# A change to a kernel

A Trainium2 kernel in raw Bass. Each change is traced through the code before it is run; then its result is given, and at the end why.

## The inputs

From the reference program:

~~~python
D_MODEL = 1024
BATCH = 1
SEQ = 512
DEPTH = 2
EPS = 1e-6
HEAD_DIM = 64
BRANCH_W = 512
N_BRANCH = 4
HG_HEADS = 8
HG_DK = 64
HG_DV = 64
HG_CHUNK = 64
MLA_HEADS = 8
MLA_Q_RANK = 256
MLA_KV_RANK = 128
MLA_NOPE = 64
MLA_ROPE = 32
MLA_V = 64
ROPE_BASE = 10000.0
MAX_POS_OFFSET = 4096
DIFF_HEADS = 4
DIFF_QK = 64
DIFF_V = 128
SWA_Q_HEADS = 8
SWA_KV_HEADS = 2
SWA_WINDOW = 128
Q_BLOCK = 128
N_EXPERTS = 16
N_GROUPS = 4
TOP_K = 2
D_FF_EXPERT = 256
IN_SPLITS = (
    HG_HEADS * HG_DK, HG_HEADS * HG_DK, HG_HEADS * HG_DV, HG_HEADS * HG_DV,
    MLA_Q_RANK, MLA_KV_RANK, MLA_ROPE,
    DIFF_HEADS * 2 * DIFF_QK, DIFF_HEADS * 2 * DIFF_QK, DIFF_HEADS * DIFF_V,
    SWA_Q_HEADS * HEAD_DIM, SWA_KV_HEADS * HEAD_DIM, SWA_KV_HEADS * HEAD_DIM,
    N_BRANCH * D_MODEL,
)
N_IN = sum(IN_SPLITS)
SPLIT_POINTS = tuple(sum(IN_SPLITS[:i + 1]) for i in range(len(IN_SPLITS) - 1))
kernel_name = 'hybrid_gated_hgrn2_mla_diff_swa_moe'
~~~

The reference program's inputs, by name, type and shape:

~~~text
x: float32 [1, 512, 1024]
c: float32 [1, 1024]
positions: int32 [1, 512]
ada_w: float32 [2, 1024, 6144]
ada_b: float32 [2, 6144]
norm_mix: float32 [2, 1024]
norm_ffn: float32 [2, 1024]
w_in: float32 [2, 1024, 8864]
hg_lb_logits: float32 [2, 512]
hg_onorm: float32 [2, 64]
mla_q_norm: float32 [2, 256]
mla_kv_norm: float32 [2, 128]
mla_w_uq: float32 [2, 256, 768]
mla_w_ukv: float32 [2, 128, 1024]
mla_qk_norm: float32 [2, 2, 96]
diff_qk_norm: float32 [2, 2, 64]
diff_lam: float32 [2, 4, 64]
diff_onorm: float32 [2, 128]
swa_qk_norm: float32 [2, 2, 64]
swa_sinks: float32 [2, 8]
w_branch: float32 [2, 4, 512, 1024]
w_out: float32 [2, 1024, 1024]
router_w: float32 [1024, 16]
router_bias: float32 [16]
moe_w_gate: float32 [2, 16, 1024, 256]
moe_w_up: float32 [2, 16, 1024, 256]
moe_w_down: float32 [2, 16, 256, 1024]
~~~

## The kernel

This version passes the check below. Parts that the changes do not touch are left out, as marked.

~~~python
import math
from contextlib import ExitStack, contextmanager
import numpy as np
import concourse.bass as bass
from concourse import mybir
from concourse.alu_op_type import AluOpType as ALU
F32, F32R, I32 = mybir.dt.float32, mybir.dt.float32r, mybir.dt.int32
ACT = mybir.ActivationFunctionType
AX = mybir.AxisListType.X
P = 128
D, S, DEPTH = 1024, 512, 2
NT, NC = S // P, D // P
EPS = 1e-6
HEADS, HD = 8, 64
QR, KVR, NOPE, ROPE = 256, 128, 64, 32
# ... lines 16 to 18 left out
BW, NB = 512, 4
NE, NG, FF = 16, 4, 256
PER = NE // NG
SLOT = 2048
RING = 4
GATES = 32
GATE_SLOTS = {"hgrn": 5, "mla": 2, "diff": 5, "swa": 4}
FIRST_GATE = {"hgrn": 0, "mla": 10, "diff": 14, "swa": 24}
LEVELS = 7
# ... lines 28 to 43 left out
ROW_AT = {}
# ... lines 45 to 51 left out
        self.eng, self.name, self.rate = eng, name, rate
        self.count, self.frames = {}, []
    def value(self, kind, sem, less=0):
        key = kind, sem.name
        v, fixed = None, self.count.get(key, 0) + (sem.name.rstrip("0123456789") in PRIMED) - less
        path = ()
        for loop, i, before in self.frames:
# ... lines 59 to 67 left out
    def mark(self, sem, n=1):
        key = "seen", sem.name
        self.count[key] = self.count.get(key, 0) + n
    def next(self, sem, n=1):
        self.mark(sem, n)
        return self.value("seen", sem)
    def so_far(self, sem):
        return self.value("seen", sem)
    def gives(self, sem, n=1):
        key = "sent", sem.name
        self.count[key] = self.count.get(key, 0) + n
        return n
    def given(self, sem, less=0):
        return self.value("sent", sem, less)
# ... lines 82 to 89 left out
        for key, c in done.items():
            self.rate[self.name, path, key] = c
            self.count[key] = self.count.get(key, 0) + c * n
class Sweep:
# ... lines 94 to 100 left out
    def first(self, n):
# ... lines 102 to 104 left out
    def banks(self, n):
        return (6, 7) if self.kind == "diff" else (6 + n % 2,)
    def blocks(self, n):
        t = self.tile(n)
# ... lines 109 to 121 stand in the diff
    return [("ada", 4 * s + u + i) for i in range(2)]
RING_ORDER = ([("ada", n) for n in range(8)] + [(c, u) for c in ("hf", "hq", "hi", "hg") for u in range(2)]
# ... lines 124 to 132 stand in the diff
    n, j = divmod(l * len(RING_ORDER) + RING_ORDER.index(key), RING)
    return j, n
# ... lines 135 to 141 left out
def quarters(per, starts):
    at = {}
    for n, key in starts.items():
# ... lines 145 to 160 left out
def strewn(lag):
    units = NT * (LEVELS + 1)
    at = {}
    for i, key in enumerate([("gate", 1), ("gate", 2), ("gate", 3), ("gate", 4), ("c", 0), ("c", 1)]):
# ... lines 165 to 168 left out
def build(nc, a, out, rate):
    with ExitStack() as ctx:
# ... lines 171 to 176 left out
        ring = sb("ring", RING, SLOT)
        WH = sb("WH", 2, SLOT)
        X = sb("X", NC, S)
        H = sb("H", NC, S)
        M16 = sb("M16", 4096)
        Y = sb("Y", NB, NT, S)
        TM = sb("TM", NT, 1024)
        CM = sb("CM", NT, 416)
        DQK = sb("DQK", NT, 1024)
# ... lines 186 to 188 left out
        ident = sb("ident", P)
# ... lines 190 to 192 left out
        lmask = sb("lmask", LEVELS, P)
# ... lines 194 to 219 left out
        done = sb("done", 4)
# ... lines 221 to 245 left out
        ps = ctx.enter_context(nc.psum_tensor("ps", [P, 8, 512], F32))
        def signal(name):
            return ctx.enter_context(nc.semaphore(name))
        def signals(name, n=2):
            return [signal(f"{name}{i}") for i in range(n)]
        filled, emptied, handed = (signals(n, 8) for n in ("filled", "emptied", "handed"))
        slot_loaded, slot_used = (signals(n, RING) for n in ("slot_loaded", "slot_used"))
# ... lines 253 to 257 left out
        (rows_gathered, rows_used, turned, turn_copied, gate_up_done, hidden_ready, down_done,
         y_ready, y_stored, mixed, mixed_turned) = (signals(n) for n in (
# ... lines 260 to 272 stand in the diff
         h_copied, h_stored,
# ... lines 274 to 280 stand in the diff
             "normed", "gained", "rowmax_ready", "probs_ready", "x_ready",
             "h_copied", "h_stored", "routed", "expert_used", "silu_ready", "hidden_turned",
             "hidden_copied", "first_scaled", "mixed_used", "scaled", "summed", "act_high", "act_ready"))
        waited = signal("waited")
        h_dram = nc.dram_tensor("h_rows", (S, D), F32).ap()
        gate_dram = nc.dram_tensor("gate_logits", (GATES // 4, P, 4, S), F32).ap()
        x_dram = nc.dram_tensor("x_cols", (P, NC * S), F32).ap()
        y_dram = nc.dram_tensor("y_rows", (2 * S, D), F32).ap()
        block = ctx.enter_context(nc.Block())
        def row(name, lo=0, n=None):
            at, w = ROW_AT[name]
# ... lines 292 to 294 left out
        def bank3(b, k, n):
            return ps[:, b, 0:k * n].rearrange("p (k n) -> p k n", k=k)
        def tt(t):
            return slice(t * P, (t + 1) * P)
        def heads(ap, n):
            return ap.rearrange("p (h d) -> p h d", h=n)
        def flat(ap):
            return ap.rearrange("p a b -> p (a b)")
        def spread(ap, n):
# ... lines 304 to 309 stand in the diff
        xin = M16[:, :].rearrange("p (t d) -> p t d", t=NT)
        hgQ, hgB, hgK = M3[:, 0:4], M3[:, 4:8], Y[:, 2]
        hgO = Y[:, 3]
        hgE = [Y[:, 0, i] for i in range(2)]
        hgQs = [Y[:, 0, 2 + i] for i in range(2)]
        hgKs = [Y[:, 1, i] for i in range(2)]
        hgQin = [Y[:, 1, 2 + i] for i in range(2)]
        attnT = [[heads(DQK[:, i, h * S:(h + 1) * S], NT) for h in range(2)] for i in range(2)]
# ... lines 318 to 339 left out
        low = [rounded("ring", j * SLOT, SLOT) for j in range(RING)]
        Hc, Mc = ([x[:, k] for k in range(NC)] for x in (H, M3))
        M_r = chunks(rounded("M16", 0, NC * S))
        gates_out = {"hgrn": [sqkv[:, i * S:(i + 1) * S] for i in range(2)]}
# ... lines 344 to 349 stand in the diff
        w_ukv = [flat(Y[:, 1])[:, 1536:2048], SC[:, 5]]
        experts = ([flat(Y[:, b]) for b in range(NB)] + [ring[:, j] for j in range(RING)]
                   + [flat(x[:, 2 * i:2 * i + 2]) for x in (TM, DQK) for i in range(2)])
        h_tok = [sqkv[:, t * D:(t + 1) * D] for t in range(3)] + [flat(DVt[:, :, :])[:, 0:D]]
# ... lines 354 to 366 left out
        acc = spare[:, 0:D], sc[:, 4 * S:]
# ... lines 368 to 371 left out
        def norm_of(step, t):
            if step == "hg_norm":
                return hgO[:, t], SC[:, 0], HEADS, HD
            if step == "c_norm":
                w, at = ((QR, 0), (KVR, QR))[t]
# ... lines 377 to 385 left out
        def _(eng):
            p = Program(eng, "sp", rate)
            def alone():
                eng.sem_inc(waited, 1)
# ... lines 390 to 394 left out
            due = {}
            def gate_store(n):
                kind = max((k for k in FIRST_GATE if FIRST_GATE[k] <= n), key=FIRST_GATE.get)
                eng.wait_ge(gates_copied, p.next(gates_copied))
                alone()
                eng.dma_start(gate_dram[n // 4, :, n % 4], gates_out[kind][n % 2]).then_inc(
                    gates_stored[n % 2], p.gives(gates_stored[n % 2], 16))
            def load(key, parts):
                j, n = ring_place(l, key)
                for c in due.pop(n * RING + j - RING, ()):
                    gate_store(c)
                eng.wait_ge(slot_used[j], n + 1)
                alone()
                for dst, src in parts(j):
                    eng.dma_start(dst, src).then_inc(slot_loaded[j], p.gives(slot_loaded[j], 16))
            def layer(name, i):
                ap = a[name][bass.ds(i, 1)]
                return ap.rearrange("a b c -> (a b) c") if len(ap.shape) == 3 else ap
            def cols(w, c0, n):
                def parts(j):
                    src = w.rearrange("(k p) n -> p k n", p=P)
                    dst = ring[:, j, 0:NC * n].rearrange("p (k n) -> p k n", k=NC)
                    for h in range(4):
                        yield dst[:, 2 * h:2 * h + 2], src[:, 2 * h:2 * h + 2, bass.ds(c0, n)]
                return parts
            for l in range(DEPTH):
                eng.wait_ge(params_used, p.so_far(params_used))
                p.mark(params_used)
                for name, w in ROWS:
                    src = a[name][bass.ds(l, 1)]
                    if len(src.shape) == 3:
                        src = src.rearrange("a b c -> a (b c)")
                    eng.dma_start(row(name), src.partition_broadcast(P).rearrange("p a w -> p (a w)")).then_inc(
                        params_loaded, p.gives(params_loaded, 16))
                for lo, name, n in ((0, "ada_b", 48), (48, "norm_mix", NC), (56, "norm_ffn", NC)):
                    eng.dma_start(pcols[lo:lo + n, :],
                                         a[name][bass.ds(l, 1)].rearrange("a (k p) -> (a k) p", p=P)).then_inc(
                        params_loaded, p.gives(params_loaded, 16))
                w_in = layer("w_in", l)
                def branch(q):
                    def parts(j):
                        src = a["w_branch"][bass.ds(l, 1), q % NB].rearrange("a (k p) n -> p (a k) n", p=P)
# ... lines 437 to 442 stand in the diff
                    if key == ("c", 2):
                        eng.wait_ge(stage_done, p.next(stage_done))
# ... lines 445 to 475 stand in the diff
                        if kind == "gate":
                            j, n = ring_place(l, key)
                            due[n * RING + j] = (2 * i, 2 * i + 1)
                        load(key, cols(w_in, COL[FIRST[kind]] + i * 256, KVR + ROPE if kind == "ckv" else 256))
# ... lines 480 to 486 left out
                eng.wait_ge(stage_done, p.next(stage_done))
# ... lines 488 to 514 left out
        def _(eng):
# ... lines 516 to 518 left out
            def alone():
                eng.sem_inc(waited, 1)
            owed = []
            def later(sem):
                owed.append(sem)
# ... lines 524 to 526 left out
            def mm(o, lhsT, rhs, start=True, stop=True, last=False, transpose=False):
                if transpose:
                    ins = nc.tensor.transpose(o, lhsT, rhs)
                else:
                    ins = nc.tensor.matmul(o, lhsT, rhs, start=start, stop=stop)
                if owed and not last:
                    ins.then_inc(owed[0], p.gives(owed.pop(0)))
                return ins
            def turn(o, src, k=P, last=False):
# ... lines 536 to 644 left out
            held = {}
            def levels(pr):
# ... lines 647 to 656 left out
                for lv in range(LEVELS + 1):
# ... lines 658 to 664 left out
                    for hp in range(2):
                        free((lv % 2) * 4 + hp)
                    for c in range(NT):
                        for hp in range(2):
# ... lines 669 to 675 stand in the diff
                    if lv:
                        later(qk_used[i])
                    gates("hgrn", pr * (LEVELS + 1) + lv, NT * (LEVELS + 1))
                    if lv == 4:
# ... lines 680 to 687 left out
            def chunk_outputs(pr):
# ... lines 689 to 693 left out
                for c in range(NT):
# ... lines 695 to 697 left out
                    for h in range(2):
                        last = c == 3 and h == 1
                        ins = mm(o[:, h * HD:(h + 1) * HD], attnT[pr % 2][h][:, c], TM[:, c, pr * P + h * HD:pr * P + (h + 1) * HD], c == 0, c == 0 or h == 1, last=last)
                        if last:
                            ins.then_inc(filled[b], p.gives(filled[b]))
                            p.mark(emptied[b])
# ... lines 704 to 710 stand in the diff
                        last = k == 1
                        ins = mm(bank(f, 384), cT[:, k, tt(t)], w_uq[:, k, f * 384:(f + 1) * 384], k == 0, k == 1, last=last)
# ... lines 713 to 715 left out
                for f in range(2):
                    free(6 + f)
                    mm(bank(6 + f), cT[:, 2, tt(t)], w_ukv[f], last=True).then_inc(
# ... lines 719 to 790 left out
            def section(b, s=0):
# ... lines 792 to 855 left out
            for l in range(DEPTH):
# ... lines 857 to 881 left out
                later(stage_done)
                eng.wait_ge(gates_copied, p.next(gates_copied))
# ... lines 884 to 889 stand in the diff
                for g in range(2):
                    for br in range(NB):
                        wb, used = slot(("branch", g * NB + br))
                        wb = heads(wb, 4)
# ... lines 894 to 1067 left out
        def _(eng):
            p = Program(eng, "act", rate)
            def split_high(key, parts=None):
                j, n = ring_place(l, key)
                i, m = split_place(l, key)
                size, at = split_size(key), 0
                if parts is None or parts == 0:
                    eng.wait_ge(slot_loaded[j], 64 * (n + 1))
                    eng.wait_ge(split_used[i], m + 1)
                if parts is not None:
                    size, at = SLOT // 4, SLOT // 4 * parts
                act(high[i][:, at:at + size], ring[:, j, at:at + size], ACT.Copy).then_inc(
                    high_ready[i], p.gives(high_ready[i], 4 if parts is None else 1))
            def acts_high(src, dst, after=None):
                for x, y in zip(src, dst):
                    if after is not None:
                        eng.wait_ge(after, p.next(after))
                    act(y, x, ACT.Copy).then_inc(act_high, p.gives(act_high))
            for b in (2, 3, 6, 7):
                eng.sem_inc(emptied[b], 1)
                eng.sem_inc(handed[b], 1)
# ... lines 1089 to 1105 stand in the diff
            eng.wait_ge(scalar_step, p.given(scalar_step))
            act(lbw[:, 1], lbw[:, 1], ACT.Ln, bias=consts[:, 1:2]).then_inc(tables_ready, p.gives(tables_ready))
# ... lines 1108 to 1136 left out
            def shift(at, to, sem):
                for c in range(NC):
                    eng.wait_ge(scaled, p.next(scaled))
                    act(to[c], H[:, c], ACT.Identity, bias=mod[:, at + c:at + c + 1]).then_inc(sem, p.gives(sem))
# ... lines 1141 to 1185 left out
            def do(step_, i):
# ... lines 1187 to 1238 left out
                elif step_ == "swa_turn":
                    for t in range(NT):
                        eng.wait_ge(filled[2], p.next(filled[2]))
                        act(swaQ[:, :, tt(t)], bank3(2, 4, P), ACT.Copy).then_inc(
# ... lines 1243 to 1249 left out
            for l in range(DEPTH):
                exp_and_ln()
                eng.wait_ge(x_ready, p.so_far(x_ready))
                eng.dma_start(x_dram, flat(X[:, :, :])).then_inc(x_spilled, p.gives(x_spilled, 16))
                feature_norm()
                eng.wait_ge(lamsum_ready, p.next(lamsum_ready))
                act(lams[:, 2:4], lams[:, 0:2], ACT.Exp).then_inc(lamexp_ready, p.gives(lamexp_ready))
                for u in range(2):
                    split_high(("hf", u))
                eng.wait_ge(x_spilled, p.given(x_spilled))
                shift(0, H_hi, h_high)
                for u in range(2):
                    split_high(("hq", u))
                L, fb, kf = flat(hgO), flat(hgB), flat(hgK)
                eng.wait_ge(decay_step, p.next(decay_step))
                act(L, fb, ACT.Abs).then_inc(scalar_step, p.gives(scalar_step))
                eng.wait_ge(scalar_step, p.given(scalar_step))
                act(L, L, ACT.Exp, scale=-1.0).then_inc(scalar_step, p.gives(scalar_step))
                eng.wait_ge(scalar_step, p.given(scalar_step))
                act(L, L, ACT.Ln, bias=consts[:, 1:2]).then_inc(log_ready, p.gives(log_ready))
                eng.wait_ge(decay_step, p.next(decay_step))
                act(kf, kf, ACT.Exp).then_inc(k_ready, p.gives(k_ready))
                split_high(("hi", 0))
                eng.wait_ge(decay_step, p.next(decay_step))
                act(L, L, ACT.Abs).then_inc(scalar_step, p.gives(scalar_step))
                eng.wait_ge(scalar_step, p.given(scalar_step))
                act(L, L, ACT.Exp, scale=-1.0).then_inc(scalar_step, p.gives(scalar_step))
                eng.wait_ge(scalar_step, p.given(scalar_step))
                act(L, L, ACT.Ln, bias=consts[:, 1:2]).then_inc(log_ready, p.gives(log_ready))
# ... lines 1279 to 1286 left out
                for u in range(2):
                    for t in range(NT):
                        b = 2 + t % 2
                        eng.wait_ge(filled[b], p.next(filled[b]))
                        act(TM[:, t, 512 + u * 256:512 + (u + 1) * 256], bank(b, 256), ACT.Silu).then_inc(
# ... lines 1292 to 1300 left out
                for pr in range(4):
                    for j in range(9):
# ... lines 1303 to 1312 stand in the diff
                        else:
                            eng.wait_ge(ks_ready[i], p.so_far(ks_ready[i]))
                            eng.wait_ge(qs_ready[i], p.so_far(qs_ready[i]))
                            act(hgE[i], hgB[:, pr], ACT.Exp).then_inc(e_ready[i], p.gives(e_ready[i]))
                        if j == 3:
                            ends = heads(hgB[:, pr], NT)[:, :, P - 1]
                            act(edec[:, :], ends, ACT.Exp).then_inc(edec_ready, p.gives(edec_ready))
                            eng.wait_ge(filled[2], p.next(filled[2]))
                            act(KdT[pr % 2], bank3(2, 4, P), ACT.Copy).then_inc(emptied[2], p.gives(emptied[2]))
# ... lines 1322 to 1325 left out
                    if pr:
                        eng.wait_ge(filled[6 + (pr - 1) % 2], p.next(filled[6 + (pr - 1) % 2]))
                        act(hgO[:, :, tt(pr - 1)], bank3(6 + (pr - 1) % 2, 4, P), ACT.Copy).then_inc(
# ... lines 1329 to 1399 left out
                for t in range(NT):
                    eng.wait_ge(y_loaded[t], p.next(y_loaded[t], 16))
                    act(y_two[t][:, 0], y_two[t][:, 0], ACT.Copy, scale=weigh[:, 0, t:t + 1]).then_inc(
# ... lines 1403 to 1408 left out
            eng.wait_ge(out_stored, p.given(out_stored))
        @block.vector
        def _(eng):
            p = Program(eng, "dve", rate)
            def acts_low(src, dst, hi):
# ... lines 1414 to 1443 stand in the diff
                size, at = split_size(key), 0
                if parts is not None:
                    size, at = SLOT // 4, SLOT // 4 * parts
                eng.wait_ge(high_ready[i], 4 * m + (4 if parts is None else parts + 1))
# ... lines 1448 to 1451 left out
            def section(b, s):
                eng.wait_ge(filled[b], p.next(filled[b]))
                v.tensor_tensor(mod[:, bass.ds(s, NC)], bank(b, NC), colT[:, bass.ds(s, NC)], ALU.add).then_inc(
# ... lines 1455 to 1458 left out
            for sem in (params_used, x_ready):
                eng.sem_inc(sem, 1)
# ... lines 1461 to 1467 stand in the diff
            eng.wait_ge(vector_step, p.given(vector_step))
            v.scalar_tensor_tensor(out=lbw[:, 1], in0=lbw[:, 0], scalar=-1.0, in1=lbw[:, 0],
# ... lines 1470 to 1509 left out
            for i, sign in ((0, 1.0), (1, -1.0)):
# ... lines 1511 to 1514 left out
                v.scalar_tensor_tensor(out=dst, in0=dst, scalar=-1.0, in1=lbw[:, 1],
                                            op0=ALU.mult, op1=ALU.subtract).then_inc(
                    vector_step, p.gives(vector_step))
                eng.wait_ge(vector_step, p.given(vector_step))
            for c in range(NC):
                eng.wait_ge(filled[c % 2], p.next(filled[c % 2]))
                v.tensor_copy(X[:, c], bank(c % 2)).then_inc(
                    (handed if c == NC - 1 else emptied)[c % 2], p.gives((handed if c == NC - 1 else emptied)[c % 2]))
            def feature_norm(scale_at, norm_at, low=False):
# ... lines 1524 to 1531 left out
                        h_low(c - 1)
                if low:
                    h_low(NC - 1)
            def h_low(c):
                eng.wait_ge(h_high, p.next(h_high))
                v.scalar_tensor_tensor(out=H_lo[c], in0=H[:, c], scalar=mod[:, c:c + 1], in1=H_hi[c].bitcast(F32),
                                       op0=ALU.add, op1=ALU.subtract).then_inc(h_ready, p.gives(h_ready))
            def head_norm(x, tmp, n, d):
                x = x if len(x.shape) == 3 else heads(x, n)
                eng.wait_ge(squares_ready, p.next(squares_ready))
                tmp = tmp if len(tmp.shape) == 3 else heads(tmp, n)
# ... lines 1543 to 1545 left out
            def even_tiles(dst, n=256):
                for t in (0, 2):
                    eng.wait_ge(filled[t // 2], p.next(filled[t // 2]))
                    to = dst(t)
                    v.tensor_copy(to, bank(t // 2, n) if len(to.shape) == 2 else bank3(t // 2, 4, HD)).then_inc(
# ... lines 1551 to 1654 left out
            for l in range(DEPTH):
# ... lines 1656 to 1709 left out
                eng.wait_ge(log_ready, p.next(log_ready))
                for c in range(4):
                    v.scalar_tensor_tensor(out=hgK[:, c], in0=hgK[:, c], scalar=lbc[:, NT + c:NT + c + 1],
                                                  in1=hgO[:, c], op0=ALU.add, op1=ALU.subtract).then_inc(
# ... lines 1714 to 1718 left out
                v.tensor_tensor(flat(fb), flat(fb), flat(hgO), ALU.subtract).then_inc(
                    vector_step, p.gives(vector_step))
                eng.wait_ge(vector_step, p.given(vector_step))
                for c in range(4):
                    v.tensor_scalar(hgO[:, c], fb[:, c], -1.0, lbc[:, c:c + 1], ALU.mult, ALU.add).then_inc(
                        (decay_step if c == 3 else vector_step), p.gives((decay_step if c == 3 else vector_step)))
# ... lines 1725 to 1730 stand in the diff
                                                  in1=hgO[:, c], op0=ALU.max, op1=ALU.add).then_inc(
                        vector_step, p.gives(vector_step))
# ... lines 1733 to 1751 left out
                def decay(g):
                    pr, j = divmod(g, 9)
                    i = g % 2
                    if j == 8 or g == 36:
                        return
# ... lines 1757 to 1774 stand in the diff
                        alone()
# ... lines 1776 to 1783 stand in the diff
                    for j in range(9):
                        g = 9 * pr + j
                        i = g % 2
                        if j < 8:
                            decay(g + 1)
# ... lines 1789 to 1795 stand in the diff
                        else:
                            p.mark(e_ready[i])
# ... lines 1798 to 1828 left out
                held = None
                for g in range(2):
                    for br in range(NB):
                        q = g * NB + br
                        eng.wait_ge(gates_ready, p.next(gates_ready))
                        for j in range(4):
# ... lines 1835 to 1841 left out
                            else:
                                eng.wait_ge(added[j % 2], p.so_far(added[j % 2]))
                                p.mark(added[j % 2])
# ... lines 1845 to 1854 stand in the diff
                        v.memset(done[:, 2:3], 0.0).then_inc(gates_used, p.gives(gates_used))
                        if q == 0:
                            v.memset(done[:, 3:4], 0.0).then_inc(params_used, p.gives(params_used))
# ... lines 1858 to 1865 left out
                eng.wait_ge(x_back, p.next(x_back, 16))
                for c in range(NC):
                    i = c % 2
                    eng.wait_ge(filled[i], p.next(filled[i]))
                    v.scalar_tensor_tensor(out=X[:, c], in0=bank(i), scalar=mod[:, 2 * NC + c:2 * NC + c + 1],
                                                     in1=X[:, c], op0=ALU.mult, op1=ALU.add).then_inc(
# ... lines 1872 to 1959 left out
                rank, n_of, extra, upto, first = place_of[:, 1], *(counts[:, k] for k in range(4))
# ... lines 1961 to 2040 left out
        def _(eng):
# ... lines 2042 to 2044 left out
            def alone():
                eng.sem_inc(waited, 1)
# ... lines 2047 to 2064 left out
            for lv in range(LEVELS):
                h = 1 << lv
                n = P // (2 * h)
                up = lmask[:, lv].rearrange("p (n a h) -> p n a h", n=n, a=2)[:, :, 1]
# ... lines 2069 to 2151 left out
            for l in range(DEPTH):
                p.mark(handed[2])
                eng.wait_ge(rows_ready, p.next(rows_ready))
                alone()
                for pr in range(4):
                    for j in range(9):
# ... lines 2158 to 2161 left out
                            continue
                        eng.wait_ge(e_ready[i], p.next(e_ready[i]))
# ... lines 2164 to 2170 stand in the diff
                            p.mark(attn_used[pr % 2])
                            eng.tensor_tensor(hgQin[pr % 2], hgQ[:, pr], hgE[i], ALU.mult).then_inc(
# ... lines 2173 to 2244 left out
    for _ in range(2):
# ... lines 2246 to 2249 left out
~~~

## The check

Each version is built for the chip and then run in the instruction-level simulator with its race detector on. The run must end, and the outputs must be finite and agree with the reference within bounds. A version can fail by a data race, a semaphore race, a deadlock, NaN or inf, wrong values, a read of memory that it has not written, or a refusal by the build. The simulator fills memory that was never written with NaN and refuses most reads of bytes that still belong to an earlier tile. The race detector takes semaphore waits and drains, with what follows from them, as order. Queue order serves between TensorE's matmuls and transposes, except in the row-tile case below; on another engine it does not order a compute instruction's write after an earlier compute instruction's read, whatever the distance. It also counts as data races, when nothing orders them, two engines on one PSUM bank and 32-partition quadrant, reads included; two matmuls from different row tiles of one tiling mode into one bank and quadrant; and two Pool instructions in which different Q7 cores both read or both write the same 16 partitions, the cores being counted from each operand's start partition. A wait on an engine's compute instruction covers its earlier compute instructions. Most reads of SBUF or PSUM bytes last written under another tensor's name are refused, padding included.

## Change 1, to the kernel above

~~~diff
--- before.py
+++ after.py
@@ -109,13 +109,13 @@
         return list(range(max(t - 1, 0) if self.kind == "swa" else 0, t + 1))
 MLA, DIFF, SWA = Sweep("mla", HEADS), Sweep("diff", DH), Sweep("swa", HEADS)
 SCHEDULE = [("hg_norm", 0), ("c", 0), ("ada", 0), ("c", 1), ("hg_y", 0), ("c_norm", 0), ("ada", 1), ("c", 2),
-            ("section", 2), ("c_turn", 0), ("up", 0), ("c", 3), ("up", 1), ("turn", 0), ("c", 4),
-            ("up", 2), ("turn", 1), ("up", 3), ("turn", 2), ("ada", 2), ("c", 5), ("turn", 3),
+            ("c_turn", 0), ("up", 0), ("c", 3), ("up", 1), ("turn", 0), ("c", 4),
+            ("up", 2), ("turn", 1), ("up", 3), ("turn", 2), ("section", 2), ("ada", 2), ("c", 5), ("turn", 3),
             ("sweep", MLA), ("dif_norm", 0), ("d", 0), ("dif_norm", 1), ("ada", 3), ("d", 1), ("dif_norm", 2),
             ("d", 2), ("dif_norm", 3), ("mla_y", 0), ("swa_norm", 0), ("swa_norm", 1),
             ("swa_norm", 2), ("section", 3), ("swa_norm", 3), ("dif_turn", 0), ("swa_turn", 0),
             ("sweep", DIFF), ("dif_post", 0), ("sweep", SWA), ("dif_y", 0), ("swa_y", 0)]
-ADA_IN_MERGE = {0: 0, 1: 2, 3: 0, 4: 2}
+ADA_IN_MERGE = {0: 0, 1: 1, 3: 2, 4: 3}
 def gate_keys(kind):
     return [("gate", FIRST_GATE[kind] // 2 + i) for i in range(GATE_SLOTS[kind])]
 def ada_keys(s, u):
@@ -124,9 +124,8 @@
               + [("cq", 0), ("ckv", 0)] + gate_keys("hgrn")
               + [("c", 0), ("c", 1)] + ada_keys(2, 0) + [("c", 2), ("c", 3)] + ada_keys(2, 2)
               + [("c", 4), ("c", 5)] + ada_keys(3, 0) + gate_keys("mla")
-              + [("d", 0)] + ada_keys(3, 2) + [("d", 1), ("d", 2)] + gate_keys("diff") + gate_keys("swa")
-              + [key for q in range(2 * NB) for key in
-                 [("branch", q)] + (ada_keys(4 + q // 3, ADA_IN_MERGE[q]) if q in ADA_IN_MERGE else [])]
+              + [("d", 0), ("d", 1)] + ada_keys(3, 2) + [("d", 2)] + gate_keys("diff") + gate_keys("swa")
+              + [("branch", q) for q in range(2 * NB)]
               + [("out", u) for u in range(4)])
 SPLITS = [key for key in RING_ORDER if key[0] not in ("ada", "branch")]
 def ring_place(l, key):
@@ -260,13 +259,13 @@
              "rows_gathered", "rows_used", "turned", "turn_copied", "gate_up_done", "hidden_ready",
              "down_done", "y_ready", "y_stored", "mixed", "mixed_turned"))
         y_loaded = signals("y_loaded", NT)
-        (inputs_loaded, setup_loaded, params_loaded, out_stored) = (signal(n) for n in (
-            "inputs_loaded", "setup_loaded", "params_loaded", "out_stored"))
+        (inputs_loaded, setextra_loaded, params_loaded, out_stored) = (signal(n) for n in (
+            "inputs_loaded", "setextra_loaded", "params_loaded", "out_stored"))
         gates_stored, gates_loaded = signals("gates_stored"), signals("gates_loaded")
         vector_step, scalar_step, pool_step = (
             signal(n) for n in ("vector_step", "scalar_step", "pool_step"))
         (constants_ready, setup_ready, tables_ready, gates_done, gates_copied, gates_ready,
-         gates_used, stage_done, x_spilled, x_back, up_loaded,
+         gates_used, stage_done, x_spilled, x_back, extra_loaded,
          params_used, rows_ready, lamsum_ready, lamexp_ready, h_high, h_ready, decay_step, log_ready,
          k_ready, b_ready, qin_ready, edec_ready, squares_ready,
          sums_ready, rms_ready, normed, gained, rowmax_ready, probs_ready, x_ready,
@@ -274,7 +273,7 @@
          routed, expert_used, silu_ready, hidden_turned, hidden_copied, first_scaled, mixed_used,
          scaled, summed, act_high, act_ready) = (signal(n) for n in (
              "constants_ready", "setup_ready", "tables_ready", "gates_done", "gates_copied",
-             "gates_ready", "gates_used", "stage_done", "x_spilled", "x_back", "up_loaded",
+             "gates_ready", "gates_used", "stage_done", "x_spilled", "x_back", "extra_loaded",
              "params_used", "rows_ready", "lamsum_ready", "lamexp_ready", "h_high", "h_ready",
              "decay_step", "log_ready", "k_ready",
              "b_ready", "qin_ready", "edec_ready", "squares_ready", "sums_ready", "rms_ready",
@@ -304,6 +303,8 @@
             return ap.unsqueeze(2).to_broadcast([P, ap.shape[1], n])
         def repeat(ap, n):
             return ap.unsqueeze(1).to_broadcast([P, n, ap.shape[1]])
+        def half(ap, j, a):
+            return ap.rearrange("p (n a h) -> p n a h", a=2, h=1 << j >> 1)[:, :, a]
         def pick(ap, i):
             return ap[:, bass.ds(i, 1)].rearrange("p a s -> p (a s)")
         M3 = M16[:, :].rearrange("p (c s) -> p c s", c=NC)
@@ -344,6 +345,7 @@
         gates_out["mla"] = gates_out["diff"] = gates_out["swa"] = [
             flat(CM[:, :, :])[:, i * S:(i + 1) * S] for i in range(2)]
         gates_in = [flat(DVt[:, :, :]), sqkv[:, 0:4 * S]]
+        late_ada = [flat(x[:, 2 * i:2 * i + 2]) for x in (TM, DQK) for i in range(2)]
         act_hi = chunks(rounded("H", 0, NC * S))
         H_hi, H_lo = chunks(rounded("X", 0, NC * S)), act_hi
         w_uq = flat(Y[:, 1])[:, 0:1536].rearrange("p (k n) -> p k n", k=2)
@@ -437,6 +439,15 @@
                         for h in range(4):
                             yield ring[:, j, h * 512:(h + 1) * 512], src[:, h, bass.ds(q // NB * 512, 512)]
                     return parts
+                def gate_load(q):
+                    eng.dma_start(gates_in[q % 2], gate_dram[2 * (q % NB) + q // NB].rearrange("p c s -> p (c s)")).then_inc(
+                        gates_loaded[q % 2], p.gives(gates_loaded[q % 2], 16))
+                def late(i):
+                    for u in range(2):
+                        w = layer("ada_w", l).rearrange("(k p) n -> p k n", p=P)
+                        eng.dma_start(heads(late_ada[i % 2 * 2 + u], NC),
+                                      w[:, :, bass.ds(4 * D + (2 * i + u) * 256, 256)]).then_inc(
+                            extra_loaded, p.gives(extra_loaded, 16))
                 FIRST = dict(hf="hf", hq="hq", hi="hi", hg="hg", cq="cq", ckv="ckv", c="dq", d="sq", gate="gate")
                 for key in RING_ORDER:
                     kind, i = key
@@ -445,31 +456,41 @@
                         alone()
                         uq, ukv = layer("mla_w_uq", l), layer("mla_w_ukv", l)
                         for k in range(2):
-                            eng.dma_start(w_uq[:, k], uq[k * P:(k + 1) * P, :]).then_inc(up_loaded, p.gives(up_loaded, 16))
+                            eng.dma_start(w_uq[:, k], uq[k * P:(k + 1) * P, :]).then_inc(extra_loaded, p.gives(extra_loaded, 16))
                             eng.dma_start(w_ukv[k], ukv[:, k * 512:(k + 1) * 512]).then_inc(
-                                up_loaded, p.gives(up_loaded, 16))
+                                extra_loaded, p.gives(extra_loaded, 16))
                     if kind == "ada":
                         load(key, cols(layer("ada_w", l), i * 256, 256))
                     elif kind == "branch":
+                        if i >= 4:
+                            eng.wait_ge(gates_used, p.next(gates_used))
+                            alone()
+                            gate_load(i - 2)
+                        if i == 4:
+                            eng.wait_ge(x_spilled, p.next(x_spilled, 16))
+                            alone()
+                            eng.dma_start(flat(X[:, :, :]), x_dram).then_inc(x_back, p.gives(x_back, 16))
                         load(key, branch(i))
-                        if i == 0:
-                            for at in sorted(due):
-                                for n in due.pop(at):
-                                    gate_store(n)
+                        if i == 3:
                             for n in range(2):
                                 eng.wait_ge(gates_stored[n], p.given(gates_stored[n]))
                                 alone()
                             eng.wait_ge(stage_done, p.next(stage_done))
                             alone()
-                        elif i >= 2:
+                            gate_load(0)
+                            gate_load(1)
+                            late(0)
+                            eng.wait_ge(stage_done, p.next(stage_done))
+                            alone()
+                            late(1)
+                        if i in (5, 6):
+                            late(i - 3)
+                    elif key == ("out", 0):
+                        for q in (6, 7):
                             eng.wait_ge(gates_used, p.next(gates_used))
                             alone()
-                        eng.dma_start(gates_in[i % 2], gate_dram[2 * (i % NB) + i // NB].rearrange("p c s -> p (c s)")).then_inc(
-                            gates_loaded[i % 2], p.gives(gates_loaded[i % 2], 16))
-                        if i == 2:
-                            eng.wait_ge(x_spilled, p.next(x_spilled, 16))
-                            alone()
-                            eng.dma_start(flat(X[:, :, :]), x_dram).then_inc(x_back, p.gives(x_back, 16))
+                            gate_load(q)
+                        load(key, cols(layer("w_out", l), 0, 256))
                     elif kind == "out":
                         load(key, cols(layer("w_out", l), i * 256, 256))
                     else:
@@ -669,7 +690,10 @@
                             b = (lv % 2) * 4 + hp
                             r = slice(hp * HD, (hp + 1) * HD)
                             last = c == 3
-                            ins = mm(ps[:, b, tt(c)], k[r, tt(c)], q[r, tt(c)], last=last)
+                            if lv:
+                                ins = mm(ps[:, b, c * HD:(c + 1) * HD], k[r, tt(c)], half(q[r, tt(c)], lv, 1), last=last)
+                            else:
+                                ins = mm(ps[:, b, tt(c)], k[r, tt(c)], q[r, tt(c)], last=last)
                             if last:
                                 ins.then_inc(filled[b], p.gives(filled[b]))
                                 p.mark(emptied[b])
@@ -704,7 +728,8 @@
                 later(attn_used[pr % 2])
             def up(t):
                 if t == 0:
-                    eng.wait_ge(up_loaded, p.next(up_loaded, 64))
+                    eng.wait_ge(extra_loaded, p.next(extra_loaded, 64))
+                    p.mark(extra_loaded, 128)
                 for f in range(2):
                     free(f)
                     for k in range(2):
@@ -884,6 +909,7 @@
                 alone()
                 for step, i in SCHEDULE:
                     do(step, i)
+                later(stage_done)
                 for b in (2, 3):
                     eng.wait_ge(emptied[b], p.so_far(emptied[b]))
                     alone()
@@ -1089,17 +1115,17 @@
             act = nc.scalar.activation
             with nc.allow_non_contiguous_dma(reason="a few hundred parameters, once"):
                 eng.dma_start(cact[:, :], a["c"].rearrange("b (k p) -> p (b k)", p=P)).then_inc(
-                    setup_loaded, p.gives(setup_loaded, 16))
+                    setextra_loaded, p.gives(setextra_loaded, 16))
                 eng.dma_start(posi[:, :], a["positions"].rearrange("b (t p) -> p (b t)", p=P)).then_inc(
-                    setup_loaded, p.gives(setup_loaded, 16))
+                    setextra_loaded, p.gives(setextra_loaded, 16))
                 for i in range(2):
                     eng.dma_start(lbz[:, i], a["hg_lb_logits"][i].rearrange("(c p) -> p c", p=P)).then_inc(
-                        setup_loaded, p.gives(setup_loaded, 16))
+                        setextra_loaded, p.gives(setextra_loaded, 16))
             eng.dma_start(bias_row[:, :], a["router_bias"].rearrange("(a e) -> a e", a=1)
                                  .partition_broadcast(P).rearrange("p a e -> p (a e)")).then_inc(
-                setup_loaded, p.gives(setup_loaded, 16))
+                setextra_loaded, p.gives(setextra_loaded, 16))
             eng.wait_ge(constants_ready, p.next(constants_ready))
-            eng.wait_ge(setup_loaded, p.next(setup_loaded, 80))
+            eng.wait_ge(setextra_loaded, p.next(setextra_loaded, 80))
             act(cact[:, :], cact[:, :], ACT.Silu).then_inc(tables_ready, p.gives(tables_ready))
             eng.wait_ge(setup_ready, p.next(setup_ready))
             act(lbw[:, 1], lbw[:, 1], ACT.Exp, scale=-1.0).then_inc(scalar_step, p.gives(scalar_step))
@@ -1303,10 +1329,7 @@
                         i = (9 * pr + j) % 2
                         if j < 8:
                             eng.wait_ge(d_ready[i], p.next(d_ready[i]))
-                            if j > 0:
-                                act(hgE[i], hgE[i], ACT.Abs).then_inc(scalar_step, p.gives(scalar_step))
-                                eng.wait_ge(scalar_step, p.given(scalar_step))
-                            act(hgE[i], hgE[i], ACT.Exp, scale=-1.0).then_inc(e_ready[i], p.gives(e_ready[i]))
+                            act(hgE[i], hgE[i], ACT.Exp).then_inc(e_ready[i], p.gives(e_ready[i]))
                             p.mark(ks_ready[i])
                             if j:
                                 p.mark(qs_ready[i])
@@ -1414,30 +1437,39 @@
                 for x, y, h in zip(src, dst, hi):
                     eng.wait_ge(act_high, p.next(act_high))
                     v.tensor_tensor(y, x, h.bitcast(F32), ALU.subtract).then_inc(act_ready, p.gives(act_ready))
-            def ada(section, u, s=0, ks=range(NC)):
+            def ada(section, u, s=0):
                 places = [ring_place(l, key) for key in ada_keys(section, u)]
-                js = [j for j, _ in places]
-                w = [ring[:, j].rearrange("p (k n) -> p k n", k=NC) for j in js]
+                for j, n in places:
+                    eng.wait_ge(slot_loaded[j], 64 * (n + 1))
+                weighed([ring[:, j] for j, _ in places], u, s, range(NC), [slot_used[j] for j, _ in places])
+                if u == 2:
+                    for j, n in places:
+                        eng.wait_ge(slot_used[j], n + 2)
+                    v.tensor_copy(done[:, s:s + 1], acc[s][:, 0:1]).then_inc(summed, p.gives(summed))
+            def ada_late(i, ks):
+                if ks[0] == 0:
+                    if i == 0:
+                        p.mark(extra_loaded, 64)
+                    eng.wait_ge(extra_loaded, p.next(extra_loaded, 32))
+                weighed(late_ada[i % 2 * 2:i % 2 * 2 + 2], i % 2 * 2, 0, ks)
+                if ks[-1] == NC - 1 and i % 2:
+                        eng.wait_ge(vector_step, p.given(vector_step))
+                        v.tensor_copy(done[:, 0:1], acc[0][:, 0:1]).then_inc(summed, p.gives(summed))
+            def weighed(src, u, s, ks, used=None):
+                w = [heads(x, NC) for x in src]
                 part = [acc[s][:, (u + i) * 256:(u + i + 1) * 256] for i in range(2)]
-                if ks[0] == 0:
-                    for j, n in places:
-                        eng.wait_ge(slot_loaded[j], 64 * (n + 1))
                 for k in ks:
                     for i in range(2):
                         if k:
-                            eng.wait_ge(vector_step, p.given(vector_step, less=1 if k < NC - 1 else 1 - i))
+                            eng.wait_ge(vector_step, p.given(vector_step, less=1 if used is None or k < NC - 1 else 1 - i))
                             ins = v.scalar_tensor_tensor(out=part[i], in0=w[i][:, k], scalar=cact[:, k:k + 1],
                                                          in1=part[i], op0=ALU.mult, op1=ALU.add)
                         else:
                             ins = v.tensor_scalar(part[i], w[i][:, 0], cact[:, 0:1], None, ALU.mult)
-                        if k < NC - 1:
+                        if used is None or k < NC - 1:
                             ins.then_inc(vector_step, p.gives(vector_step))
                         else:
-                            ins.then_inc(slot_used[js[i]], 1)
-                if u == 2 and ks[-1] == NC - 1:
-                    for j, n in places:
-                        eng.wait_ge(slot_used[j], n + 2)
-                    v.tensor_copy(done[:, s:s + 1], part[0][:, 0:1]).then_inc(summed, p.gives(summed))
+                            ins.then_inc(used[i], 1)
             def split_low(key, parts=None):
                 j = ring_place(l, key)[0]
                 i, m = split_place(l, key)
@@ -1461,7 +1493,7 @@
             def alone():
                 eng.sem_inc(waited, 1)
             v = nc.vector
-            eng.wait_ge(setup_loaded, p.next(setup_loaded, 80))
+            eng.wait_ge(setextra_loaded, p.next(setextra_loaded, 80))
             eng.wait_ge(constants_ready, p.next(constants_ready))
             v.tensor_tensor(lbw[:, 0], lbz[:, 0], lbz[:, 1], ALU.subtract).then_inc(
                 vector_step, p.gives(vector_step))
@@ -1725,6 +1757,8 @@
                 split_low(("hi", 0))
                 v.memset(flat(DQK[:, 0:2]), 0.0).then_inc(vector_step, p.gives(vector_step))
                 v.memset(DQK[:, 3], 0.0).then_inc(vector_step, p.gives(vector_step))
+                v.memset(flat(Y[:, 0, 2:4]), 0.0).then_inc(vector_step, p.gives(vector_step))
+                v.memset(hgKs[1], 0.0).then_inc(vector_step, p.gives(vector_step))
                 eng.wait_ge(log_ready, p.next(log_ready))
                 for c in range(4):
                     v.scalar_tensor_tensor(out=fb[:, c], in0=fb[:, c], scalar=lbc[:, c:c + 1],
@@ -1757,18 +1791,23 @@
                     if g >= 2:
                         eng.wait_ge((qin_ready if (g - 2) % 9 == 8 else qs_ready[i]), p.so_far((qin_ready if (g - 2) % 9 == 8 else qs_ready[i])))
                         eng.wait_ge(ks_ready[i], p.given(ks_ready[i]))
-                    size = P if j == 0 else 1 << j
-                    blocks = hgB[:, pr].rearrange("p (n s) -> p n s", s=size)
-                    mid = size - 1 if j == 0 else size // 2 - 1
-                    ref = blocks[:, :, mid:mid + 1].to_broadcast([P, S // size, size])
-                    v.tensor_tensor(hgE[i].rearrange("p (n s) -> p n s", s=size), blocks, ref,
-                                           ALU.subtract).then_inc(d_ready[i], p.gives(d_ready[i]))
+                    if j == 0:
+                        blocks = heads(hgB[:, pr], NT)
+                        ref = blocks[:, :, P - 1:P].to_broadcast([P, NT, P])
+                        v.tensor_tensor(heads(hgE[i], NT), ref, blocks, ALU.subtract).then_inc(
+                            d_ready[i], p.gives(d_ready[i]))
+                        return
+                    size = 1 << j
+                    first, second = (half(hgB[:, pr], j, a) for a in range(2))
+                    ref = first[:, :, size // 2 - 1:size // 2].to_broadcast([P, S // size, size // 2])
+                    v.tensor_tensor(half(hgE[i], j, 0), ref, first, ALU.subtract)
+                    v.tensor_tensor(half(hgE[i], j, 1), second, ref, ALU.subtract).then_inc(
+                        d_ready[i], p.gives(d_ready[i]))
                 def keep(pr, lv):
                     if lv == 0:
                         eng.wait_ge(attn_used[pr % 2], p.so_far(attn_used[pr % 2]))
                         alone()
                         p.mark(attn_used[pr % 2])
-                    mask = (ident[:, :] if lv == 0 else lmask[:, lv - 1]).bitcast(I32)
                     for hp in range(2):
                         b = (lv % 2) * 4 + hp
                         eng.wait_ge(filled[b], p.next(filled[b]))
@@ -1776,8 +1815,16 @@
                         if lv:
                             eng.wait_ge(emptied[4 - lv % 2 * 4 + hp], p.given(emptied[4 - lv % 2 * 4 + hp]))
                             alone()
-                        v.copy_predicated(attnT[pr % 2][hp], repeat(mask, NT), bank3(b, NT, P)).then_inc(
-                            emptied[b], p.gives(emptied[b]))
+                        if lv:
+                            mask = half(lmask[:, lv - 1], lv, 1).bitcast(I32)
+                            n, h = mask.shape[1:]
+                            ins = v.copy_predicated(
+                                attnT[pr % 2][hp].rearrange("p c (n a h) -> p c n a h", a=2, h=h)[:, :, :, 1],
+                                mask.unsqueeze(1).to_broadcast([P, NT, n, h]),
+                                ps[:, b, 0:NT * HD].rearrange("p (c n h) -> p c n h", c=NT, h=h))
+                        else:
+                            ins = v.copy_predicated(attnT[pr % 2][hp], repeat(ident[:, :].bitcast(I32), NT), bank3(b, NT, P))
+                        ins.then_inc(emptied[b], p.gives(emptied[b]))
                 low_at = strewn(1)
                 decay(0)
                 for pr in range(4):
@@ -1789,7 +1836,8 @@
                             eng.wait_ge(e_ready[i], p.next(e_ready[i]))
                             eng.wait_ge(qk_used[i], p.so_far(qk_used[i]))
                             p.mark(qk_used[i])
-                            v.tensor_tensor(hgKs[i], hgK[:, pr], hgE[i], ALU.mult).then_inc(
+                            of = (lambda ap: half(ap, j, 0)) if j else (lambda ap: ap)
+                            v.tensor_tensor(of(hgKs[i]), of(hgK[:, pr]), of(hgE[i]), ALU.mult).then_inc(
                                 ks_ready[i], p.gives(ks_ready[i]))
                             if j:
                                 p.mark(qs_ready[i])
@@ -1845,10 +1893,10 @@
                                 v.tensor_tensor(SC[:, j], bank(i), gate, ALU.mult).then_inc(
                                     handed[i], p.gives(handed[i]))
                             if held is not None:
-                                ada(*held, 0, range(2 * j, 2 * j + 2))
+                                ada_late(held, range(2 * j, 2 * j + 2))
                         held = None
                         if q in ADA_IN_MERGE:
-                            held = 4 + q // 3, ADA_IN_MERGE[q]
+                            held = ADA_IN_MERGE[q]
                         for i in MERGE_BANKS:
                             sem = handed[i] if br else emptied[i]
                             eng.wait_ge(sem, p.given(sem))
@@ -2164,7 +2212,7 @@
                         if j < 8:
                             eng.wait_ge(qk_used[i], p.so_far(qk_used[i]))
                             p.mark(qk_used[i])
-                            eng.tensor_tensor(hgQs[i], hgQ[:, pr], hgE[i], ALU.mult).then_inc(
+                            eng.tensor_tensor(half(hgQs[i], j, 1), half(hgQ[:, pr], j, 1), half(hgE[i], j, 1), ALU.mult).then_inc(
                                 qs_ready[i], p.gives(qs_ready[i]))
                         else:
                             eng.wait_ge(attn_used[pr % 2], p.so_far(attn_used[pr % 2]))
~~~

### Trace

1. Hunks in order.
 - SCHEDULE: ("section", 2) moves behind ("turn", 2). ADA_IN_MERGE becomes {0:0, 1:1, 3:2, 4:3}.
 - RING_ORDER: the ada keys of sections 4 and 5 leave the ring, and ("d", 1) moves ahead of `ada_keys(3, 2)`.
 - Semaphores: `up_loaded` becomes `extra_loaded`, and `setup_loaded` becomes `setextra_loaded`.
 - New `half` view; new `late_ada`, four 2048-wide buffers in TM and DQK.
 - SP: new `gate_load` and `late`; branch and ("out", 0) loading is reordered.
 - PE `levels`: for lv>0 only the 64 second-half query columns of each chunk.
 - PE `up` marks 128 more on `extra_loaded`; one more `later(stage_done)` after SCHEDULE.
 - ACT: rename, and Abs and the negative scale go from the level exponentials.
 - DVE: `ada` is divided into `ada`, `ada_late` and `weighed`; two memsets are added; `decay`, `keep` and the hgKs product use halves.
 - Pool: the hgQs product uses halves.

2. Does the rename leave a wait behind? ACT gives five DMAs x 16 = 80 on `setextra_loaded`, and ACT and DVE both wait for 80 under the new name. Closed.

3. Is `half` right at the edges? `1 << j >> 1` is (1<<j)>>1. At j=1, h=1 and [P,512] splits into n=256; at j=7, h=64 and n=4. Pool and DVE call it only for j>=1, since the DVE uses the identity lambda at j=0 and the Pool skips that level through its `continue`. Pool's own mask loop takes h = 1<<lv for `lmask[:, lv]`, and `keep` reads `lmask[:, lv-1]` with h = 1<<(lv-1). These agree.

4. Do the decays keep their values? At j=0 the old exponent was -(b - last); the new one is last - b. At j>=1 the old one was -|b - ref|. With b a running sum of log decays, ref - first <= 0 and second - ref <= 0, so a plain Exp suffices. Both halves of hgE[i] are written before ACT reads all of it. The first subtract has no increment, but `d_ready` sits on the second, and a wait on an engine's compute instruction covers its earlier compute instructions.

5. Is an unwritten half read? g=0 writes all of hgKs[0]; g=1 writes only first halves of hgKs[1]. `v.memset(hgKs[1], 0.0)` fills the rest first. The matmul reads all 128 key columns, so stale second halves enter, yet finite, and the mask excludes them: level lv keeps first-half keys against second-half queries. The rhs is `half(q..., lv, 1)`, exactly what Pool wrote. The Pool write follows the memsets through `d_ready` and `e_ready`.

6. Are the PSUM shapes consistent? For lv>0, c=0..3 writes columns 0-63 up to 192-255 of bank b, and `keep` reads `ps[:, b, 0:256]` as [P,4,n,h]. The destination is [P,4,n,h] of attnT, and the mask is broadcast to the same. The two hp row tiles still go to different banks. At lv=7 n=1, h=64. Whether the builder accepts a 2-D output beside a 3-D rhs of 64 elements does not appear in the printed lines; the element counts match.

7. Are gate stores lost with the removed flush? `due` is popped when the slot's next tenant is loaded, four keys later. The last gate key is followed by branches 0..3, so the load of branch 3 pops the last entry, and only afterwards does `if i == 3` wait on `gates_stored`. Closed.

8. Do the gate loads deadlock? Loads 0 and 1 go out at i=3; i=4..7 wait for `gates_used` 1..4 and load 2..5; ("out", 0) waits for 5 and 6 and loads 6 and 7. Load q+2 follows the use of q each time. The second `stage_done` of i=3 comes with the first branch matmul, whose weights were loaded at i=0. No cycle appears.

9. Are the late buffers overwritten too early? late(2), into TM, goes out at i=5 after `gates_used` 2, that is after q=1. `held` set at q=0 makes ada_late(0) run within q=1. late(3), into DQK, follows q=2, in which ada_late(1) ran. That reuse is ordered. Where the earlier `stage_done` of i=3 is given lies in left-out lines, so the last TM reader before late(0) cannot be checked.

10. Are the `extra_loaded` totals right? Per layer, counting from its start: up 64, late(0) 96, late(1) 128, late(2) 160, late(3) 192. PE takes 64 and marks 128. DVE marks 64 at i=0, then waits for 96, 128, 160 and 192. The totals agree.

11. Does the wait for 96 mean that late(0) landed? late(0) is two DMAs of 16 on `extra_loaded`. Between it and late(1) SP has only `eng.wait_ge(stage_done, p.next(stage_done))`, a PE signal on the first branch matmul. SP never waits for late(0) itself. DVE's wait for 96 stands in q=1, after it has consumed branch 0's products, so nothing holds late(1) until that wait has passed. Four DMAs, 64 increments in all, can therefore be in flight on one semaphore against a threshold that asks for 32.

12. Could queue order save it? The Trainium skill's DMA page says that completion is not FIFO per issuing engine, and that when two DMAs in flight share a semaphore a wait for the first can pass on early increments of the second. So late(1)'s increments can meet the wait for 96 while a TM buffer is incomplete. Same-queue issue from SP does not close it.

13. Does it recur? late(2) is issued after q=1, while the wait for 128 stands in q=2; late(3) is issued after q=2, while the wait for 160 stands in q=4. Both repeat the pattern. The gate loads in flight side by side alternate over `gates_loaded[q % 2]`, and ring loads have one semaphore per slot with a refill only after use; `extra_loaded` has neither separation.

14. Is the arithmetic in `weighed` sound? With `used` None each step increments `vector_step` and waits with less=1; parts 0 and 1 alternate, so each waits for its own previous sum. The final copy waits for all. Closed.

15. Weighing: the level rewrite traces through, and the left-out TM readers stay unknown. The structural fault is the shared `extra_loaded` with late(0) and late(1) unordered against the wait for 96. It exists on every schedule, because no edge from that wait, or from late(0)'s completion, leads to late(1). The simulator's detector should report a wait that different increments can meet, already in the first layer's merge. The unordered TM read behind that wait is the same fault's consequence. The forecast is a semaphore race.

Verdict before the run: it fails with a semaphore race (chance of passing: 21 in 100).

### Result

The version failed with a semaphore race.

~~~text
SemaphoreRace: DVE (I-19171) waits for semaphore $221 extra_loaded >= 96, which can be met by SP (I-520) (incremented it to 80), SP (I-521) (incremented it to 96) and also by SP (I-524) (incremented it to 112), SP (I-525) (incremented it to 128): on hardware the wait may pass after either.
~~~

## Trying a fix

Steps 11 and 13 found it: I-520 and I-521 are `late(0)`, reaching 96, I-524 and I-525 `late(1)`, reaching 128. SP must await its earlier increments before each `late`. Splitting would need one more semaphore; $221 plus the 34 names created after it likely already reaches $255.

~~~diff
--- before.py
+++ after.py
@@ -444,4 +444,6 @@
                         gates_loaded[q % 2], p.gives(gates_loaded[q % 2], 16))
                 def late(i):
+                    eng.wait_ge(extra_loaded, p.given(extra_loaded))
+                    alone()
                     for u in range(2):
                         w = layer("ada_w", l).rearrange("(k p) n -> p k n", p=P)
~~~

SP now issues `late(1)` only after 96, `late(2)` after 128 and `late(3)` after 160, so every uncounted increment follows the counted ones. The new waits need only DMAs already issued by SP, so they add no cycle, and no total changes. The last TM and DQK readers before `late(0)` and `late(1)`, and the rewritten levels, may still hide a fault that the first stopped from showing. Chance of passing: 77 in 100.

The patched version passed the check.

The run confirms that SP's wait before each `late` removes the race, and shows no second fault in the simulator; the patched version was not run on a chip. It cures the fault but gives up the overlap of each `late` with the next: `late(0)` with `late(1)`, `late(1)` with `late(2)`, and `late(2)` with `late(3)`. The wait before `late(0)` adds nothing, since PE's wait in `up` already covers those 64. The count up to $255 assumes consecutive numbering, which no run tested.

## Why change 1 failed

The Trainium skill's DMA page gives the rule: one semaphore per in-flight slot, because early engine completions of a later DMA can fill the count that a wait for an earlier DMA asks for. It reports stale reads on trn2 from this pattern in one test program, so on a chip the weighed sums could use stale weights. In the kernel before the change these loads went through the ring, with a `slot_loaded` per slot.

The trace in hindsight. The forecast was right. Steps 10 to 13 decided it. The recurrences of step 13 follow from the code, but the message shows only the case of step 11. Step 3 on Pool's `continue`, step 4 on the running sum, step 5 on the mask and step 9 on TM's last reader rested on left-out lines. The patched version leaves the level rewrite and the TM and DQK buffers as they were and passes, so the simulator accepts the shapes of step 6, and the reuse of step 9 with SP's added waits in place.

To carry over. When loads move from per-slot semaphores to a shared one, find for each batch the edge that makes its issue follow either the consumer's wait for the previous batch or that batch's completion. Without such an edge, matching totals on one semaphore do not show which DMA has landed.
